# A change to a kernel

A Trainium2 kernel in Tile. Each change is traced through the code before it is run; then its result is given, and at the end why.

## The inputs

From the reference program:

~~~python
D_MODEL = 1024
BATCH = 1
SEQ = 512
DEPTH = 2
N_MIXERS = 4
HEAD_DIM = 64
ROPE_THETA = 500000.0
ROT_DIM = HEAD_DIM // 4
Q_BLOCK = 128
A_HEADS = 16
A_KV_HEADS = 4
A_WINDOW = 128
B_HEADS = 16
B_Q_RANK = 384
B_KV_RANK = 256
B_NOPE = 64
B_ROPE = 32
B_V = 64
C_HEADS = 16
C_KV_HEADS = 4
C_CMP_LEN = 32
C_CMP_STRIDE = 16
C_CMP_HIDDEN = 128
C_SEL_LEN = 64
C_N_SEL = 16
C_WINDOW = 512
D_HEADS = 8
D_SUB = 64
M_GROUPS = 4
M_PER_GROUP = 8
M_EXPERTS = M_GROUPS * M_PER_GROUP
M_TOPK = 2
M_HIDDEN = 512
LN_EPS = 1e-5
RMS_EPS = 1e-6
CTX_LEN = 256
GRID_W = 64
EPS = 1e-6
NEG_INF = -1e30
GLA_HEADS = 6
GLA_DK = 32
GLA_DV = 64
GLA_LOWRANK = 16
GLA_TAU = 16.0
GLA_CHUNK = 16
ROPE_BASE = 10000.0
SC_WIDTH = 256
SC_GROUPS = 4
NA_HEADS = 6
NA_DH = 64
NA_WIN_ROWS = 8
NA_WIN_COLS = 16
FFN_DIM = 2816
GLA_QK = GLA_HEADS * GLA_DK
GLA_V = GLA_HEADS * GLA_DV
NA_W = NA_HEADS * NA_DH
MIX_WIDTH = GLA_V + SC_WIDTH + NA_W
_drawn_inputs = setup_inputs
def setup_inputs(seed=0):
    out = dict(first_inputs(seed))
    for name, value in second_inputs(seed + 1).items():
        if name != "x":
            out[name + "_2"] = value
    return out
def setup_inputs(seed=0):
    import zlib
    import numpy as np
    out = dict(_drawn_inputs(seed))
    spreads = {}
    factors = {'a_sinks': 6.532,
     'b_q_norm': 8.0,
     'b_kv_norm': 7.293,
     'gla_wg2_fw_2': 2.717,
     'gla_bg_fw_2': 8.0,
     'gla_wg2_bw_2': 2.858,
     'gla_bg_bw_2': 8.0,
     'gla_norm_g_2': 6.408,
     'sc_conv_b_2': 8.0,
     'na_rpb_2': 64.0,
     'ffn_conv_b_2': 7.059,
     'norm_ffn_g_2': 2.954}
    for name, (base, spread) in spreads.items():
        noise = np.random.default_rng([zlib.crc32(name.encode()), seed]).standard_normal(out[name].shape)
        drawn = base * np.exp(spread * noise) if base else spread * noise
        out[name] = jnp.asarray(drawn.astype(out[name].dtype))
    for name, factor in factors.items():
        out[name] = (out[name] * factor).astype(out[name].dtype)
    return out
~~~

## The kernel

This version passes the check below. Parts that the changes do not touch are left out, as marked.

~~~python
import copy
from contextlib import ExitStack, contextmanager, nullcontext
import numpy as np
import concourse.bass as bass
import concourse.tile as tile
import concourse.bacc as bacc
from concourse import mybir
from concourse.bass_utils import run_bass_kernel_spmd
F32 = mybir.dt.float32
F32R = mybir.dt.float32r
BF16 = mybir.dt.bfloat16
I32 = mybir.dt.int32
# ... lines 13 to 16 left out
PSUM = bass.MemoryType.PSUM
NEG = -1e30
def shape_constants():
    p = np.arange(128)
    c = {}
    c["ident"] = np.eye(128)
    i, j = p[:, None], np.arange(256)[None, :]
    dist = 128 + i - j
    c["maskA"] = np.where((dist >= 0) & (dist < 128), 0.0, NEG)
    c["maskB"] = np.concatenate([np.zeros((128, 384)), np.where(p[None, :] <= p[:, None], 0.0, NEG)], 1)
    c["before"] = p[:, None] < p[None, :]
    c["ones"] = np.ones((128, 128))
    c["slot64"] = np.tile(np.arange(64), (128, 1))
# ... lines 30 to 35 stand in the diff
        ang = (np.arange(512, dtype=np.float32)[:, None] * inv[None, :]).astype(np.float64)
        cc = np.concatenate([np.cos(ang), np.cos(ang)], 1)
        ss = np.concatenate([-np.sin(ang), np.sin(ang)], 1)
        pk = lambda a: a.reshape(4, 128, rot).transpose(1, 0, 2).reshape(128, 4 * rot)
        return pk(cc), pk(ss)
    c["cosA"], c["sinA"] = rope(8, 16)
    c["cosB"], c["sinB"] = rope(16, 32)
    inv = (10000.0 ** (-np.arange(8) / 8)).astype(np.float32)
    t = np.arange(512)
    f = lambda a: (a.astype(np.float32)[:, None] * inv[None, :]).astype(np.float64)
    ang = np.concatenate([f(t // 64), f(t % 64)], 1)
    pk = lambda a: a.reshape(4, 128, -1).transpose(1, 0, 2).reshape(128, -1)
    c["cosC"], c["sinC"] = pk(np.repeat(np.cos(ang), 2, 1)), pk(np.sin(ang))
    same = (p[:, None] // 32) == (p[None, :] // 32)
    j, i = p[:, None], p[None, :]
    late, li = j % 32 >= 16, i % 32 >= 16
    c["Lf"] = np.where(same & li & late & (j <= i), 1, np.where(same & ~li & ~late & (j > i), -1, 0)) / 16.0
    c["Lb"] = np.where(same & ~li & ~late & (j >= i), 1, np.where(same & li & late & (j < i), -1, 0)) / 16.0
    c["half16"] = ((p[:, None] // 16) == np.arange(8)[None, :]) / 16.0
    c["chunk"] = (p[:, None] // 32) == np.arange(4)[None, :]
    c["half2"] = ((p[:, None] // 64) == np.arange(2)[None, :]) / 64.0
    e = np.zeros((128, 3, 128))
    for q in range(6):
        e[q, q // 2, 64 * (q % 2):64 * (q % 2) + 64] = 1
    c["spread6"] = e.reshape(128, 384)
    c["flip"] = p[:, None] + p[None, :] == 127
    col, cc = p[:, None] // 8, np.arange(31)[None, :]
    for nm, b, lo in (("na0", 0, 0), ("na1", 1, 8), ("na3", 3, 33)):
        q = 16 * b + col
# ... lines 65 to 71 stand in the diff
    p = np.arange(128)
    same = (p[:, None] // 32) == (p[None, :] // 32)
    f = np.where(same & (p[:, None] <= p[None, :]), -1, 0)
    b = np.where(same & (p[:, None] >= p[None, :]), -1, 0)
    return np.concatenate([f, f, b, b], 1).astype(np.int32)
CONSTS = shape_constants()
CONST_AT = {}
CONST_N = [0] * 5
for _k, _v in CONSTS.items():
    _g = 0 if _k == "ident" else 2 if _k in SECOND else 3 if _k in MOE else 4 if _k in MLA else 1
    CONST_AT[_k] = (_g, CONST_N[_g], _v.shape[1])
    CONST_N[_g] += _v.shape[1]
def packed_constants(g):
    return np.ascontiguousarray(np.concatenate([v for k, v in CONSTS.items() if CONST_AT[k][0] == g], 1))
def bcast_rows(ap, n, parts=128):
    return bass.AP(tensor=ap.tensor, offset=ap.offset, ap=[[0, parts], [1, n]])
class Net:
    def __init__(self, nc, tc, ins, ctx):
# ... lines 90 to 93 left out
        self.ident = self.c("ident")
        self.hp = self.pool(ctx, "hp", 1)
        self.wp = self.pool(ctx, "wp", 3)
        self.dp = self.pool(ctx, "dp", 1, space=bass.MemoryType.DRAM)
    def beside(self):
        b = copy.copy(self)
# ... lines 100 to 102 left out
    def pool(self, es, name, bufs, **kw):
        return es.enter_context(self.tc.tile_pool(name=name, bufs=bufs, side=self.side, reuse_waits="tile", **kw))
    def new_x(self):
        x = self.hp.tile([128, 4, 1024], F32, name="x", tag="x")
        return [x[:, t] for t in range(4)]
    def bank(self, tag, shape=(128, 512)):
        tag, bufs = self.banks.get(tag, (tag, 2))
        return self.pp.tile(list(shape), F32, name=tag, tag=tag, bufs=bufs)
    def load_consts(self, pool, g):
        self.cst[g] = pool.tile([128, CONST_N[g]], F32, name=f"cst{g}")
        self.dma(self.cst[g], self.ins[f"consts{g}"])
        if g == 2:
            self.andm = pool.tile([128, 4, 128], I32, name="andm")
            self.dma(self.andm, self.ins["masks"].rearrange("p (d i) -> p d i", d=4))
    def c(self, name):
        g, o, n = CONST_AT[name]
        return self.cst[g][:, o:o + n]
# ... lines 120 to 122 left out
    def granule(self, shape):
        return self.wp.tile(shape, F32, name="w", tag="w")
    def load_w(self, src, size=1024):
        nc = self.nc
        _, kc, n = src.shape
        step = max(1, min(kc, size // n))
        his, los = [], []
        for k0 in range(0, kc, step):
            k1 = min(kc, k0 + step)
            raw = self.granule([128, step, n])
# ... lines 133 to 137 left out
    def split_granule(self, raw, n):
        hi, lo = (self.whp.tile(list(raw.shape), F32R, name=f"w{a}", tag=f"w{a}") for a in "hl")
# ... lines 140 to 146 left out
    def stage(self, whp=0):
        with ExitStack() as es:
# ... lines 149 to 152 left out
            self.lp = self.pool(es, "lp", 2)
            yield
    def split(self, hi, lo, src):
        self.nc.scalar.copy(hi, src)
# ... lines 157 to 159 left out
        mm(ps, ah, bh, start=start, stop=False)
        mm(ps, ah, bl, start=False, stop=False)
        mm(ps, al, bh, start=False, stop=stop)
    def transpose_in(self, tiles, T):
# ... lines 164 to 166 left out
        for t, x in enumerate(tiles):
            for g in range(2):
                tp = self.bank("tp", [128, 4, 128])
                for k in range(4):
                    nc.tensor.transpose(tp[:, k], x[:, (4 * g + k) * 128:(4 * g + k + 1) * 128], self.ident)
# ... lines 172 to 174 left out
    def dense_tok(self, aT, w, tiles, kc, n, tag="mm"):
# ... lines 176 to 181 left out
    def rstd(self, var, eps, n=1):
        V = self.nc.vector
        p = var.shape[0]
        sm = lambda nm: self.sp.tile([128, n], F32, name=nm, tag=f"{nm}{n}", bufs=4)[:p]
        ve, y, b = sm("rs_v"), sm("rs_y"), sm("rs_b")
        V.tensor_scalar(ve, var, eps, None, op0=ALU.add)
        V.tensor_scalar(y.bitcast(I32), ve.bitcast(I32), -0.5, 1597463007.0, op0=ALU.mult, op1=ALU.add)
# ... lines 189 to 194 left out
    def ln_params(self, i, k):
        nc = self.nc
        gb = [self.granule([128, 1024]) for _ in range(2)]
# ... lines 198 to 200 left out
    def layer_norm(self, out, r, gb):
        nc = self.nc
        st = self.sp.tile([128, 2, 6], F32, name="ln_st")
        mv = self.sp.tile([128, 2], F32, name="ln_mv")
        for a in range(2):
            nc.vector.bn_stats(st[:, a], r[:, 512 * a:512 * a + 512])
        nc.vector.bn_aggr(mv, st)
        y = self.rstd(mv[:, 1:2], 1e-5)
        nb = self.sp.tile([128, 1], F32, name="ln_nb")
        nc.vector.scalar_tensor_tensor(nb, mv[:, 0:1], -1.0, y, op0=ALU.mult, op1=ALU.mult)
        nc.scalar.activation(out, r, AF.Identity, scale=y, bias=nb)
        nc.vector.tensor_tensor(out, out, gb[0], op=ALU.mult)
        nc.vector.tensor_tensor(out, out, gb[1], op=ALU.add)
    def rope_half(self, out, src, cos, sin, nh, rot, off):
# ... lines 215 to 218 left out
        bc = lambda a: a[:, None, :].to_broadcast([128, nh, a.shape[1]])
# ... lines 220 to 223 left out
    def swa(self, xt):
        with ExitStack() as es:
            self.psum(es, po=1)
            oT = self.pool(es, "oT", 1).tile([128, 8, 512], F32, name="oT")
            with self.stage(whp=5):
                self.load_consts(self.php, 1)
                self._swa(xt, oT)
            with self.stage(whp=8):
                return self.out_proj(oT, self.ins["a_w_o"][0], 0, lambda t: xt[t], lambda: xt)
    def _swa(self, xt, oT):
        nc, ins = self.nc, self.ins
        xT = self.transpose_in(xt, 512)
        w_in = ins["a_w_in"][0]
        wsl = lambda c0: w_in[:, c0:c0 + 512].rearrange("(k p) n -> p k n", p=128)
        sinks = self.sp.tile([128, 16], F32, name="sinks", bufs=1)
# ... lines 239 to 243 left out
        for t, ps in self.dense_tok(xT, w, range(4), 8, 512):
            kd = self.sp.tile([128, 4, 2, 64], F32, name="kd")
            pk = ps[:, :256].rearrange("p (h d) -> p h d", d=64)
            nc.scalar.copy(kd[:, :, 0, 16:], pk[:, :, 16:])
            self.rope_half(kd[:, :, 0], pk, tab("cosA", t, 16), tab("sinA", t, 16), 4, 16, 0)
            nc.scalar.copy(v[:, t], ps[:, 256:])
            nc.vector.tensor_copy(kd[:, :, 1], kd[:, :, 0])
            tp = self.bank("tp", [128, 4, 128])
            for h in range(4):
                nc.tensor.transpose(tp[:, h], kd[:, h].rearrange("p a d -> p (a d)"), self.ident)
            nc.scalar.copy(kT[:, :, t * 128:t * 128 + 128], tp)
        def q_slice(s):
            w = self.load_w(wsl(512 * s))
            qT = self.lp.tile([128, 4, 512], F32, name="qT")
            for t, ps in self.dense_tok(xT, w, range(4), 8, 512):
                q = self.sp.tile([128, 8, 64], F32, name="q")
                pq = ps.rearrange("p (h d) -> p h d", d=64)
                nc.scalar.copy(q[:, :, 16:], pq[:, :, 16:])
                self.rope_half(q, pq, tab("cosA", t, 16), tab("sinA", t, 16), 8, 16, 0)
                tp = self.bank("tp", [128, 4, 128])
                for h in range(4):
                    nc.tensor.transpose(tp[:, h], q[:, 2 * h:2 * h + 2].rearrange("p a d -> p (a d)"), self.ident)
                nc.scalar.copy(qT[:, :, t * 128:t * 128 + 128], tp)
            return qT
        def attend(s, qT, t):
            for hk in range(2):
# ... lines 270 to 273 left out
                pm = self.lp.tile([128, 4, 256], F32, name="pm")
# ... lines 275 to 313 left out
    def pv(self, pm, nh, nk, v_of, out):
# ... lines 315 to 317 left out
        for c in range(ncn):
            tp = self.bank("tp", [128, 4, 128])
            for g in range(nh):
                nc.tensor.transpose(tp[:, g], pm[:, g, 128 * c:128 * c + 128], self.ident)
            pT = self.lp.tile([128, 4, 128], F32, name="pT", bufs=2)
            (nc.scalar.copy if c % 2 else nc.vector.tensor_copy)(pT[:, :nh], tp[:, :nh])
            for g in range(nh):
                q = 64 * (g % 2)
                nc.tensor.matmul(po[q:q + 64, g // 2], v_of(g, c), pT[:, g], start=c == 0 and g < 2, stop=c == ncn - 1,
                                 skip_group_check=True)
        nc.scalar.copy(out, po)
    def out_proj(self, oT, w_o, i, x_in, x_out):
        nc = self.nc
        ws = [self.w_cols(w_o, c, 512) for c in (0, 512)]
        lnp = self.ln_params(i, 0)
        parts = self.token_parts(oT)
        xs = x_out()
        for t, x in enumerate(xs):
            src = x_in(t)
            for s, w in enumerate(ws):
                ps = self.bank("mm")
                for k in range(8):
                    self.mm3(ps, parts[t][0][:, k], parts[t][1][:, k], w[0][k], w[1][k], k == 0, k == 7)
# ... lines 341 to 346 stand in the diff
        for t in range(aT.shape[2] // 128):
            parts.append([self.lp.tile([128, 8, 128], F32R, name=f"c{a}", bufs=aT.shape[2] // 128) for a in "hl"])
            self.split(*parts[t], aT[:, :, 128 * t:128 * t + 128])
        return parts
    def reload(self, t):
        x = self.lp.tile([128, 1024], F32, name="xin", bufs=4)
        self.nc.sync.dma_start(x, self.xd[128 * t:128 * t + 128])
        return x
    def mla(self, xt):
        with ExitStack() as es:
            self.psum(es, sc=1, po=1)
            with ExitStack() as e2:
# ... lines 359 to 362 left out
                with self.stage(whp=4):
                    self.mla_down(xt, cT, kr)
# ... lines 365 to 367 left out
            with self.stage(whp=8):
                return self.out_proj(oT, self.ins["b_w_o"][0], 1, self.reload, self.new_x)
    def mla_down(self, xt, cT, kr):
        nc, ins = self.nc, self.ins
        xT = self.transpose_in(xt, 512)
        w_d = ins["b_w_down"][0]
        col = lambda nm, n: ins[nm][0].rearrange("(k p) -> p k", p=128)
        gains = self.sp.tile([128, 5], F32, name="gains", bufs=1)
# ... lines 376 to 379 left out
        for c0, n, k0, kn in ((0, 384, 0, 3), (384, 288, 3, 2)):
            w = self.load_w(w_d[:, c0:c0 + n].rearrange("(k p) n -> p k n", p=128))
            d = 128 * kn
            for t, ps in self.dense_tok(xT, w, range(4), 8, n):
                ss = self.sp.tile([128, 1], F32, name="ss")
                cn = self.lp.tile([128, 384], F32, name="cn")
# ... lines 386 to 393 left out
                for k in range(kn):
                    nc.tensor.transpose(tp[:, k], cn[:, 128 * k:128 * k + 128], self.ident)
# ... lines 396 to 401 left out
    def mla_heads(self, cT, kr, oT):
# ... lines 403 to 407 left out
        def heads_T(src, dst, t):
            tp = self.bank("tp", [128, 4, 128])
            for h in range(4):
                nc.tensor.transpose(tp[:96, h], src[:, h], self.ident)
            for a in range(2):
                nc.scalar.copy(dst[a][:, :, t * 128:t * 128 + 128], tp[:96, 2 * a:2 * a + 2])
        def project(s):
            qT = [self.lp.tile([96, 2, 512], F32, name="qTB", bufs=4) for _ in range(2)]
            kT = [self.lp.tile([96, 2, 512], F32, name="kTB", bufs=4) for _ in range(2)]
            v = self.lp.tile([128, 4, 256], F32, name="vB")
            w = self.load_w(w_ukv[:, 512 * s:512 * s + 512].rearrange("(k p) n -> p k n", p=128))
            for t, ps in self.dense_tok(ckv, w, range(4), 2, 512):
# ... lines 420 to 422 left out
                nc.vector.tensor_copy(kk[:, :, 64:], kr[:, t:t + 1].to_broadcast([128, 4, 32]))
                nc.scalar.copy(v[:, t].rearrange("p (h d) -> p h d", d=64), pk[:, :, 64:])
                heads_T(kk, kT, t)
            w = self.load_w(w_uq[:, 384 * s:384 * s + 384].rearrange("(k p) n -> p k n", p=128))
            for t, ps in self.dense_tok(cq, w, range(4), 3, 384):
                pq = ps.rearrange("p (h d) -> p h d", d=96)
                q = self.sp.tile([128, 4, 96], F32, name="qB")
                nc.scalar.copy(q[:, :, :64], pq[:, :, :64])
# ... lines 431 to 433 left out
        def attend(s, qT, kT, v):
            for a in range(2):
                for t in range(4):
                    nk = 128 * t + 128
                    mask = self.c("maskB")[:, 512 - nk:]
                    pm = self.lp.tile([128, 2, 512], F32, name="pmB")
# ... lines 440 to 448 left out
                            oT[:, 2 * s + a:2 * s + a + 1, t * 128:t * 128 + 128])
        qk = [project(0)]
        for s in range(4):
            if s < 3:
                qk.append(project(s + 1))
            attend(s, *qk[s])
    def moe(self, i, xt, y_rows, meanwhile):
# ... lines 456 to 462 stand in the diff
        V = nc.vector
        wr = self.lp.tile([128, 8, 36], F32, name="wr", bufs=1)
        with nc.allow_non_contiguous_dma(reason="router weights"):
            nc.sync.dma_start(wr[:, :, :4], ins["moe_w_group"][i].rearrange("(k p) n -> p k n", p=128))
            nc.sync.dma_start(wr[:, :, 4:], ins["moe_w_expert"][i].rearrange("(k p) n -> p k n", p=128))
        lg = sm([128, 4, 36], "lg")
        for t in range(4):
            xT = self.lp.tile([128, 8, 128], F32, name="xTr", tag="xg")
            for g in range(2):
                tp = self.bank("tp", [128, 4, 128])
                for k in range(4):
                    nc.tensor.transpose(tp[:, k], xt[t][:, (4 * g + k) * 128:(4 * g + k + 1) * 128], self.ident)
                (V.tensor_copy if g else nc.scalar.copy)(xT[:, 4 * g:4 * g + 4], tp)
# ... lines 476 to 479 left out
        bc = lambda a, n: a[:, :, None].to_broadcast([128, 4, n])
        row = lambda nm, n: self.c(nm)[:, None, :].to_broadcast([128, 4, n])
        def first_max(src, n, iota, out, mx):
            V.tensor_reduce(mx, src, axis=AX.X, op=ALU.max)
            key = sm([128, 4, n], f"key{n}")
            V.tensor_tensor(key, src, bc(mx, n), op=ALU.is_equal)
            V.scalar_tensor_tensor(key, key, -64.0, row(iota, n), op0=ALU.mult, op1=ALU.add)
            kmin = sm([128, 4], "kmin")
            V.tensor_reduce(kmin, key, axis=AX.X, op=ALU.min)
            V.tensor_tensor(out, key, bc(kmin, n), op=ALU.is_equal)
        gm, og, eg, gs = sm([128, 4], "gm"), sm([128, 4, 4], "og"), sm([128, 4, 4], "eg"), sm([128, 4], "gs")
        first_max(lg[:, :, :4], 4, "group4", og, gm)
        V.tensor_tensor(eg, lg[:, :, :4], bc(gm, 4), op=ALU.subtract)
        nc.scalar.activation(eg, eg, AF.Exp)
        V.tensor_reduce(gs, eg, axis=AX.X, op=ALU.add)
        el = sm([128, 4, 32], "el")
        V.tensor_scalar(og, og, 1.0, -NEG, op0=ALU.subtract, op1=ALU.mult)
        V.tensor_tensor(el.rearrange("p t (g e) -> p t g e", g=4), lg[:, :, 4:].rearrange("p t (g e) -> p t g e", g=4),
                        og[:, :, :, None].to_broadcast([128, 4, 4, 8]), op=ALU.add)
        M1, M2, v1, v2 = sm([128, 4, 32], "M1"), sm([128, 4, 32], "M2"), sm([128, 4], "v1"), sm([128, 4], "v2")
        first_max(el, 32, "expert32", M1, v1)
        V.scalar_tensor_tensor(el, M1, 3 * NEG, el, op0=ALU.mult, op1=ALU.add)
        first_max(el, 32, "expert32", M2, v2)
        W1, W2 = self.php.tile([128, 4], F32, name="W1"), self.php.tile([128, 4], F32, name="W2")
        V.tensor_tensor(v2, v2, v1, op=ALU.subtract)
        nc.scalar.activation(v2, v2, AF.Exp)
        V.scalar_tensor_tensor(v1, v2, 1.0, gs, op0=ALU.add, op1=ALU.mult)
        V.reciprocal(W1, v1)
        V.tensor_tensor(W2, W1, v2, op=ALU.mult)
        M = sm([128, 4, 32], "M")
        V.tensor_tensor(M, M1, M2, op=ALU.add)
        pr = self.bank("mm", [128, 5, 32])
        first = True
        for t in range(5):
            for u in range(min(t + 1, 4)):
                lhs = self.c("before") if u == t else self.c("ones")
                nc.tensor.matmul(pr[:, t], lhs, M[:, u], start=first, stop=t == 4 and u == 3, skip_group_check=True)
                first = False
# ... lines 518 to 521 left out
        V.tensor_scalar(ov, n_e, 64.0, None, op0=ALU.is_gt)
# ... lines 523 to 530 left out
        nov = sm([128, 1], "nov", I32)
        V.tensor_copy(nov, oe[:, 31:32])
        ob = sm([128, 32], "obx")
        V.tensor_tensor(ob, oe, ov, op=ALU.subtract)
        lt, R, tmp = sm([128, 4, 32], "lt"), sm([128, 4, 32], "R"), sm([128, 4, 32], "tmp")
        far = sm([128, 32], "far")
        bce = lambda a: a[:, None, :].to_broadcast([128, 4, 32])
        V.tensor_scalar(lt, rank, 64.0, None, op0=ALU.is_ge)
        V.tensor_scalar(far, ob, 64.0, 1984.0, op0=ALU.mult, op1=ALU.add)
        V.scalar_tensor_tensor(far, self.c("expert32"), -64.0, far, op0=ALU.mult, op1=ALU.add)
        V.tensor_tensor(R, lt, bce(far), op=ALU.mult)
        V.tensor_tensor(R, R, rank, op=ALU.add)
        V.scalar_tensor_tensor(R, row("expert32", 32), 64.0, R, op0=ALU.mult, op1=ALU.add)
        idx = []
        for nm, m in (("idx1", M1), ("idx2", M2)):
            V.tensor_tensor(tmp, R, m, op=ALU.mult)
            f = sm([128, 4], nm + "f")
            V.tensor_reduce(f, tmp, axis=AX.X, op=ALU.add)
            ix = self.php.tile([128, 4], I32, name=nm)
            V.tensor_copy(ix, f)
            idx.append(ix)
# ... lines 552 to 569 stand in the diff
            for k in range(8):
                for r, w in ((slice(0, 64), wg), (slice(64, 128), wu)):
                    nc.tensor.matmul(ps[r], xg[:, k], w[k], start=k == 0, stop=k == 7)
            hid = self.lp.tile([128, 512], F32, name="hid")
            nc.scalar.activation(hid[64:], ps[:64], AF.Silu)
            V.tensor_tensor(hid[64:], hid[64:], ps[64:], op=ALU.mult)
            tp = self.bank("tp", [128, 4, 64])
            for k in range(4):
                nc.tensor.transpose(tp[:, k], hid[64:, k::4], self.ident[64:, 64:])
            hT = self.lp.tile([128, 4, 64], F32, name="hT")
            V.tensor_copy(hT, tp)
            py = self.bank("mm")
            for k in range(4):
                for h in range(2):
# ... lines 584 to 598 stand in the diff
                for src, kk in ((w_g, 8), (w_u, 8), (w_d, 4)):
                    parts = []
                    for h in range(4):
                        w = stream([128, kk // 4, 4096 // kk])
                        nc.sync.dma_start(w, src[e].rearrange("(p k) f -> p k f", k=kk)[:, h * kk // 4:(h + 1) * kk // 4])
                        parts += [w[:, k] for k in range(kk // 4)]
                    ws.append(parts)
                y = self.lp.tile([128, 512], F32, name="y")
                expert(xg[:, :, 64 * j:64 * j + 64], *ws, y)
                for h in range(2):
                    nc.gpsimd.dma_start(y_rows[64 * e:64 * e + 64, 512 * h:512 * h + 512], y[64 * h:64 * h + 64])
        meanwhile()
# ... lines 611 to 613 left out
        with tc.For_i(0, n_over, 1):
            V.tensor_scalar(tau, tau, 1.0, None, op0=ALU.add)
            ind, tmp1, eid, obe = sm([128, 32], "ind"), sm([128, 32], "tmp1"), sm([128, 1], "eid"), sm([128, 1], "obe")
            V.tensor_scalar(ind, ob, tau, None, op0=ALU.is_le)
            V.scalar_tensor_tensor(ind, oe, tau, ind, op0=ALU.is_gt, op1=ALU.mult)
            V.scalar_tensor_tensor(tmp1, ind, 1.0, self.c("expert32"), op0=ALU.mult, op1=ALU.mult, accum_out=eid)
            V.scalar_tensor_tensor(tmp1, ind, 1.0, ob, op0=ALU.mult, op1=ALU.mult, accum_out=obe)
            rko = sm([128, 4, 1], "rko")
            for t in range(4):
                V.scalar_tensor_tensor(tmp1, ind, 1.0, rkm[:, t], op0=ALU.mult, op1=ALU.mult, accum_out=rko[:, t])
# ... lines 624 to 630 stand in the diff
                view = src.rearrange("l e (p h k) f -> (l e p h) (k f)", h=4, k=kk // 4)
                for h in range(4):
                    V.scalar_tensor_tensor(fi, eid, 128.0, self.c("part"), op0=ALU.mult, op1=ALU.add)
                    V.tensor_scalar(fi, fi, 4.0, float(4 * 32 * 128 * i + h), op0=ALU.mult, op1=ALU.add)
                    wi = self.sp.tile([128, 1], I32, name="wi")
                    V.tensor_copy(wi, fi)
                    w = stream([128, 1024])
                    nc.gpsimd.indirect_dma_start(out=w, out_offset=None, in_=view,
                                                 in_offset=bass.IndirectOffsetOnAxis(ap=wi[:, :1], axis=0))
                    w = w.rearrange("p (k f) -> p k f", k=kk // 4)
                    parts += [w[:, k] for k in range(kk // 4)]
                ws.append(parts)
            y = self.lp.tile([128, 512], F32, name="y")
            expert(xg[:, :, :64], *ws, y)
            V.scalar_tensor_tensor(fi, tau, 128.0, self.c("half_row"), op0=ALU.mult, op1=ALU.add)
            V.tensor_scalar(fi, fi, 4096.0, None, op0=ALU.add)
            yi = self.sp.tile([128, 1], I32, name="yi")
            V.tensor_copy(yi, fi)
            nc.gpsimd.indirect_dma_start(out=y_rows.rearrange("r (h c) -> (r h) c", h=2),
# ... lines 650 to 668 stand in the diff
        with ExitStack() as es:
            self.psum(es)
            wp = self.pool(es, "adw", 4)
            lp = self.pool(es, "adp", 1)
            cc = lp.tile([128, 8, 2], F32, name="cc")
            for r, nm in enumerate(("c_2", "c_ctx_2")):
                src = ins[nm] if nm == "c_ctx_2" else ins[nm][0]
                with nc.allow_non_contiguous_dma(reason="two small vectors"):
                    nc.sync.dma_start(cc[:, :, r], src.rearrange("(p k) -> p k", k=8))
            sT = lp.tile([128, 8, 32], F32, name="sT")
            nc.vector.memset(sT, 0.0)
            nc.scalar.activation(sT[:, :, :2], cc, AF.Silu)
            for l in range(2):
                w = ins["w_ada_2"][l].rearrange("(p k) n -> p k n", k=8)
                for b in range(3):
# ... lines 684 to 694 left out
                    row = lp.tile([128, 512], F32, name="row")
                    cols = [slice(c, c + 512) for c in range(2048 * b, 2048 * b + 2048, 512)]
                    for q, c in enumerate(cols):
                        self.dma(row[32 * q:32 * q + 32], bcast_rows(ins["b_ada_2"][l, c], 512, 32))
                    nc.vector.tensor_tensor(row, ps, row, op=ALU.add)
                    for q, c in enumerate(cols):
# ... lines 701 to 703 left out
    def columns(self, l):
        nc, ins = self.nc, self.ins
        with ExitStack() as es:
# ... lines 707 to 709 left out
            rows = lambda ap: ap.rearrange("(a p) -> a p", p=128)
            nc.vector.memset(pr, 0.0)
            cw, sw = ins["ffn_conv_w_2"][l], ins["sc_conv_w_2"][l]
            for nm, src in (("mix", ins["norm_mix_g_2"][l]), ("ffn", ins["norm_ffn_g_2"][l]), ("cw0", cw[0]), ("cw1", cw[1]),
# ... lines 714 to 716 left out
                self.dma(pr[a:a + src.shape[0] // 128, q], rows(src))
# ... lines 718 to 721 left out
            for st in range(2):
                m = rows(self.mod[l, st])
# ... lines 724 to 726 left out
            for q in range(2):
                nc.tensor.transpose(ps[:, q], pr[:, q], self.ident)
            nc.tensor.transpose(ps[:, 2, :64], mr, self.ident[:64, :64])
# ... lines 730 to 747 left out
    def modulated(self, pool, xs, st, which):
        nc = self.nc
        T = 128 * len(xs)
        xh = pool.tile([128, 8, T], F32R, name="xTh", tag="xTh")
        xl = pool.tile([128, 8, T], F32R, name="xTl", tag="xTl")
        for t, x in enumerate(xs):
            y = self.token_rstd(x)
            for g in range(2):
# ... lines 756 to 758 left out
                for k in range(4):
                    nc.tensor.transpose(tp[:, k], xn[:, 128 * k:128 * k + 128], self.ident)
# ... lines 761 to 770 left out
    def t2k(self, shape):
        return self.lp.tile(shape, F32, name="t2k", tag="t2k", bufs=4 if self.side == "left" else 3)
# ... lines 773 to 785 left out
        ps = self.bank("mm")[:n, :T]
# ... lines 787 to 794 left out
    def mixer(self, l, st, xs=None, src=None, dst=None):
# ... lines 796 to 800 left out
        with ExitStack() as es:
# ... lines 802 to 806 left out
            with ExitStack() as e2:
                self.g6 = self.pool(e2, "g6", 8 if lat else 6)
                self.gp = self.pool(e2, "gp", 2)
                self.ends = self.gp.tile([128, 1728 if lat else 192], F32, name="ends", bufs=1)
# ... lines 811 to 815 left out
                with ExitStack() as e3:
                    xp = self.pool(e3, "xTp", 1)
                    self.lp = self.pool(e3, "lp", 2)
                    if lat:
                        xT = self.modulated(xp, xs, st, 0)
# ... lines 821 to 830 left out
                with ExitStack() as e3:
                    self.lp = self.pool(e3, "lp", 2)
# ... lines 833 to 838 left out
                if not lat:
                    for o, a in ((0, self.sfin), (192, self.kcT), (960, self.cv)):
                        n = a.shape[1] * a.shape[2]
                        self.dma(self.ctx_out[l][:, o:o + n].rearrange("p (a b) -> p a b", a=a.shape[1]), a)
            if last:
                return
            with ExitStack() as e2:
                if lat:
                    self.whp = self.pool(e2, "whp", 8)
                    self.lp = self.pool(e2, "lp", 2)
                    return self.add_gated(self.reload, self.new_x, ins["w_out_2"][l], l, st)
                xs = self.rows_in(e2, src)
                self.wp = self.pool(e2, "bw", 2)
                self.whp = self.pool(e2, "whp", 2)
                self.lp = self.pool(e2, "lp", 1)
                self.add_gated(lambda t: xs[t], lambda: xs, ins["w_out_2"][l], l, st)
                self.rows_out(dst, xs)
    def rows_in(self, es, src):
        xp = self.pool(es, "xp", 1)
        xs = [xp.tile([128, 1024], F32, name=f"xc{t}") for t in range(src.shape[0] // 128)]
        for t, x in enumerate(xs):
            self.dma(x, src[128 * t:128 * t + 128])
        return xs
    def rows_out(self, dst, xs):
        for t, x in enumerate(xs):
            self.dma(dst[128 * t:128 * t + 128], x)
    def add_gated(self, x_in, x_out, w_src, l, st):
        nc = self.nc
        g = self.lp.tile([128, 1024], F32, name="grow", bufs=1)
# ... lines 868 to 874 left out
        xs, src = x_out(), [x_in(t) for t in range(len(parts))]
        todo = [(t, c) for t in range(len(parts)) for c in range(0, 1024, n)]
        for t, c in todo if lat else sorted(todo, key=lambda a: a[1]):
# ... lines 878 to 884 left out
            nc.vector.tensor_tensor(xs[t][:, c:c + n], src[t][:, c:c + n], y, op=ALU.add)
        return xs
    def in_heads(self, l, w_in, xT, T, lat, last):
        nc, V = self.nc, self.nc.vector
        nt = T // 128
        g6 = lambda nm, shape, dt=F32: self.g6.tile(shape, dt, name=nm, tag="g6")
# ... lines 891 to 920 left out
        for t, ps in self.dense_tok(xT, w, range(nt), 8, 384):
# ... lines 922 to 932 left out
        for t, ps in self.dense_tok(xT, w, range(nt), 8, 416):
# ... lines 934 to 940 left out
        nc, V = self.nc, self.nc.vector
# ... lines 942 to 961 left out
        for j, ps in chunks(O["nav"], 384):
# ... lines 963 to 968 left out
        for j, ps in chunks(O["nak"], 384):
# ... lines 970 to 973 left out
        for j, ps in chunks(O["naq"], 384):
            nc.scalar.activation(grid(self.nqT[:, j]), psg(ps), AF.Copy, scale=0.125)
        self.rT = g6("rT", [128, 3, T])
        for j, ps in chunks(O["r"], 384):
            nc.scalar.activation(self.rT[:, j], ps, AF.Silu)
        hold = {}
        for c, ps in chunks(O["b"], 768):
# ... lines 981 to 1002 left out
    def pv_head(self, pm, vs, po, par):
        nc = self.nc
        for a in range(0, len(vs), 4):
            part = vs[a:a + 4]
# ... lines 1007 to 1013 left out
    def na(self, l):
        nc, V = self.nc, self.nc.vector
        pad = self.rpb_padded(l)
        for b in range(4):
# ... lines 1018 to 1027 left out
            for j in range(3):
                po = self.bank("po", [128, 128])
                for par in range(2):
                    h = 2 * j + par
                    rows = slice(64 * par, 64 * par + 64)
# ... lines 1033 to 1065 left out
    def ctx_attention(self, T):
        nc, V = self.nc, self.nc.vector
        for t in range(T // 128):
            for j in range(3):
                po = self.bank("po", [128, 128])
                for par in range(2):
                    h = 2 * j + par
                    rows = slice(64 * par, 64 * par + 64)
# ... lines 1074 to 1087 left out
        nc, V = self.nc, self.nc.vector
# ... lines 1089 to 1093 left out
        V.scalar_tensor_tensor(self.z, self.z, 0.0, e, op0=ALU.min, op1=ALU.subtract)
    def gla(self, l, T, lat, last):
        nc, V = self.nc, self.nc.vector
        nt, nch = T // 128, T // 32
        g6 = lambda nm, shape: self.g6.tile(shape, F32, name=nm, tag="g6")
        one = lambda nm, shape: self.sp.tile(shape, F32, name=nm, tag=f"{nm}{nt}", bufs=1)
# ... lines 1100 to 1104 left out
        two = lambda a: a[:, None, :].to_broadcast([128, 2, 192])
        d2 = lambda a: a.rearrange("p (d f) -> p d f", d=2)
        for t in range(nt):
            q, k = qk[:, t, :192], qk[:, t, 192:]
            pb = self.bank("sc")
            for d, nm in enumerate(("Lf", "Lb")):
# ... lines 1111 to 1125 left out
            for src, dst, cp in ((qd, qdT, nc.scalar.copy), (ki[:, t], kiT, V.tensor_copy)):
                tp = self.bank("tp", [128, 4, 128])
                for b in range(3):
                    nc.tensor.transpose(tp[:, b], src[:, 128 * b:128 * b + 128], self.ident)
# ... lines 1130 to 1136 left out
        X = self.gp.tile([128, 3, nch, 64], F32, name="X", bufs=1)
        state = lambda j: X[:, :, j] if j >= 0 else self.sfin if lat else None
        for t in range(nt):
            vm = []
            for c in (0, 2):
                vm.append(g6("vm", [128, 2, 384]))
                for n in range(2):
                    V.tensor_scalar(vm[-1][:, n], vv[:, t], self.c("chunk")[:, c + n:c + n + 1], None, op0=ALU.mult)
            for d in range(2):
# ... lines 1146 to 1153 left out
                for rows, b in ((slice(0, 128), 2 * d), (half, 1)):
                    dst = X[rows, b, j:j + 4]
                    nc.scalar.copy(dst if d == 0 else dst[:, ::-1], pu[rows, b - d])
# ... lines 1157 to 1167 left out
        for rows, b, o in ((slice(0, 128), 0, 0), (slice(0, 64), 1, 0), (slice(64, 128), 1, 1), (slice(0, 128), 2, 1)):
            nc.gpsimd.tensor_copy(dn[rows, b], se[rows, b, o:o + nch])
        for t in range(nt):
            def scores(g):
                rows = slice(32 * g, 32 * g + 32)
                pa = self.bank("sc", [128, 4, 128])
                for b in range(3):
                    nc.tensor.matmul(pa[:, b], kiT[rows, t, b], qdT[rows, t, b], start=True, stop=True)
                am = self.gp.tile([128, 3, 128], F32, name="am")
                V.tensor_tensor(am.bitcast(I32), pa[:, :3].bitcast(I32), self.andm[:, g // 2:g // 2 + 3], op=ALU.bitwise_and)
# ... lines 1178 to 1180 left out
            def intra(po, g, am):
                for b in range(3):
                    h = (4 * b + g) % 6
                    nc.tensor.matmul(out(po, 4 * b + g), vv[:, t, 64 * h:64 * h + 64], am[:, b], start=b == 0, stop=False,
                                     skip_group_check=True)
            def inter(po, g):
                for n in range(4):
                    for a in range(g, 12, 4):
                        j = 4 * t + n if a < 6 else nch - 1 - 4 * t - n
                        if state(j - 1) is not None:
                            cols = slice(32 * n, 32 * n + 32)
                            rows = slice(32 * g, 32 * g + 32)
                            nc.tensor.matmul(out(po, a)[:, cols], state(j - 1)[rows, a // 4], qdT[rows, t, a // 4, cols],
                                             start=False, stop=False, skip_group_check=True)
# ... lines 1195 to 1200 left out
            V.tensor_tensor(q4, q4, dn[:, :, 4 * t:4 * t + 4, None].to_broadcast([128, 3, 4, 32]), op=ALU.mult)
            for g in (0, 1):
                inter(po, g)
            nc.scalar.copy(oT, po)
# ... lines 1205 to 1210 left out
    def gla_norm(self, T):
        nc, V = self.nc, self.nc.vector
# ... lines 1213 to 1216 left out
        ss = self.sp.tile([128, 4, 6], F32, name="gss", bufs=1)
# ... lines 1218 to 1225 left out
        for t in range(nt):
            ps = self.bank("tp")
            nc.tensor.transpose(ps[:6, :128], y[:, 6 * t:6 * t + 6], self.ident)
# ... lines 1229 to 1234 left out
    def ffn(self, l, st, xs=None, rows=None):
        nc, V, ins = self.nc, self.nc.vector, self.ins
# ... lines 1237 to 1240 left out
        with ExitStack() as es:
# ... lines 1242 to 1245 left out
            if not lat:
                xs = self.rows_in(es, rows)
                self.wp = self.pool(es, "bw", 3)
            self.whp = self.pool(es, "whp", 6 if lat else 3)
            self.lp = self.pool(es, "lp", 2)
            xT = self.modulated(php, xs, st, 2)
# ... lines 1252 to 1254 left out
            for g0 in range(0, 22, size):
                G = min(size, 22 - g0)
                gT = [php.tile([128, size, T], F32R, name=f"gT{a}", tag=f"gT{a}") for a in "hl"]
                for j in range(g0, g0 + G):
                    ws = []
                    for k0 in range(0, 8, kn):
                        raw = self.granule([128, kn, 256])
# ... lines 1262 to 1265 left out
                        ws.append(self.split_granule(raw, kn))
# ... lines 1267 to 1273 left out
                    for h in range(2):
                        f = self.lp.tile([128, T], F32, name="cv", tag=f"cv{h}")
                        i = 22 * h + j
                        self.conv3(f, up[h], self.pc("cw0", i), self.pc("cw1", i), self.pc("cw2", i), self.pc("cb", i), T)
                        y.append(f)
# ... lines 1279 to 1281 left out
                for s in range(4):
                    c = slice(256 * s, 256 * s + 256)
                    w = self.load_w(w_dn[128 * g0:128 * (g0 + G), c].rearrange("(k p) n -> p k n", p=128), 256 * kn)
                    for t, ps in self.dense_tok(gT, w, range(nt), G, 256, tag="dn"):
                        yg = self.t2k([128, 256])
                        V.tensor_tensor(yg, ps, grow[:, c], op=ALU.mult)
                        V.tensor_tensor(xs[t][:, c], xs[t][:, c], yg, op=ALU.add)
            if not lat:
                self.rows_out(rows, xs)
            elif l == 0:
                self.rows_out(self.xd, xs)
    def whole(self, out):
        nc, ins = self.nc, self.ins
        xs = self.new_x()
        for t in range(4):
            nc.sync.dma_start(xs[t], ins["x"][0, 128 * t:128 * t + 128])
        y_rows = self.dp.tile([3072, 1024], F32, name="y_rows")
# ... lines 1299 to 1301 left out
        self.xd = self.dp.tile([512, 1024], F32, name="xd")
        xc = self.dp.tile([256, 1024], F32, name="xctx")
        b = self.beside()
        with ExitStack() as es:
            z = b.pool(es, "z", 1).tile([128, 1024], F32, name="z")
            nc.gpsimd.memset(z, 0.0)
            for r in range(2048, 3072, 128):
                nc.gpsimd.dma_start(y_rows[r:r + 128], z)
        def first():
            b.ada()
            b.columns(0)
            b.mixer(0, 1, src=ins["ctx_2"][0], dst=xc)
        def then():
            b.ffn(0, 1, rows=xc)
# ... lines 1316 to 1324 stand in the diff
        with self.stage():
            g = self.php.tile([128, 1024], F32, name="fg")
            nc.sync.dma_start(g, bcast_rows(ins["final_norm_g_2"], 1024))
            for t in range(4):
                y = self.token_rstd(xs[t])
                o = self.lp.tile([128, 1024], F32, name="fo")
                nc.vector.scalar_tensor_tensor(o, xs[t], y, g, op0=ALU.mult, op1=ALU.mult)
# ... lines 1332 to 1337 left out
def kernel(**inputs):
    nc = bacc.Bacc("TRN2", target_bir_lowering=False, num_devices=1)
    arrays = {n: np.ascontiguousarray(inputs[n]) for n in INPUTS}
    arrays.update({f"consts{g}": packed_constants(g) for g in range(5)})
    arrays["masks"] = shape_masks()
    ins = {n: nc.dram_tensor(f"in_{n}", a.shape, mybir.dt.from_np(a.dtype), kind="ExternalInput").ap()
# ... lines 1344 to 1349 left out
~~~

## The check

Each version is built for the chip and then run in the instruction-level simulator with its race detector on. The run must end, and the outputs must be finite and agree with the reference within bounds. A version can fail by a data race, a semaphore race, a deadlock, NaN or inf, wrong values, a read of memory that it has not written, or a refusal by the build. The simulator fills memory that was never written with NaN and refuses most reads of bytes that still belong to an earlier tile. Tile gives a tile its slot at its first write; tiles of one tag take their slots in the order in which the code first writes them, while other ready work may be reordered; a deadlock over slots is found when the kernel is built.

## Change 1, to the kernel above

~~~diff
--- before.py
+++ after.py
@@ -30,6 +30,7 @@
     c["group4"] = np.tile(np.arange(4), (128, 1))
     c["expert32"] = np.tile(np.arange(32), (128, 1))
     c["part"] = p[:, None]
+    c["token"] = 128 * np.arange(4)[None, :] + p[:, None]
     c["half_row"] = (2 * (p % 64) + p // 64)[:, None]
     def rope(half, rot):
         inv = (1.0 / (500000.0 ** (np.arange(half) * (2.0 / rot)))).astype(np.float32)
@@ -65,7 +66,7 @@
         s0 = np.clip(q - 8, 0, 48)
         c[nm] = np.where((lo + cc >= s0) & (lo + cc < s0 + 16), 0.0, NEG)
     return {k: v.astype(np.float32) for k, v in c.items()}
-MOE = ("before", "ones", "slot64", "group4", "expert32", "part", "half_row")
+MOE = ("before", "ones", "slot64", "group4", "expert32", "part", "token", "half_row")
 MLA = ("maskB", "cosB", "sinB")
 SECOND = ("cosC", "sinC", "Lf", "Lb", "half16", "chunk", "half2", "spread6", "flip", "na0", "na1", "na3")
 def shape_masks():
@@ -341,6 +342,7 @@
                 c = slice(512 * s, 512 * s + 512)
                 nc.vector.scalar_tensor_tensor(x[:, c], src[:, c], 4 ** 0.25, ps, op0=ALU.mult, op1=ALU.add)
             self.layer_norm(x, x, lnp)
+            nc.sync.dma_start(self.xd[128 * t:128 * t + 128], x)
         return xs
     def token_parts(self, aT):
         parts = []
@@ -456,7 +458,7 @@
         with ExitStack() as es, self.stage():
             self.psum(es)
             self.load_consts(self.php, 3)
-            self._moe(i, xt, y_rows, meanwhile)
+            return self._moe(i, xt, y_rows, meanwhile)
     def _moe(self, i, xt, y_rows, meanwhile):
         nc, ins, tc = self.nc, self.ins, self.tc
         sm = lambda shape, nm, dt=F32: self.sp.tile(shape, dt, name=nm, tag=nm, bufs=1)
@@ -552,18 +554,32 @@
         rkm = self.php.tile([128, 4, 32], F32, name="rkm")
         V.scalar_tensor_tensor(rkm, rank, 1.0, M, op0=ALU.add, op1=ALU.mult)
         V.tensor_scalar(rkm, rkm, -1.0, None, op0=ALU.add)
-        def gather(rk, n):
-            oh = self.lp.tile([128, 4, 2, 64], F32, name="oh")
-            V.tensor_tensor(oh[:, :, :n], self.c("slot64")[:, None, None, :].to_broadcast([128, 4, n, 64]),
-                            rk[:, :, :, None].to_broadcast([128, 4, n, 64]), op=ALU.is_equal)
+        def slots(rks, n):
+            ps = self.bank("tp")
+            for a, rk in enumerate(rks):
+                oh = self.lp.tile([128, 4, 2, 64], F32, name="oh")
+                V.tensor_tensor(oh[:, :, :n], self.c("slot64")[:, None, None, :].to_broadcast([128, 4, n, 64]),
+                                rk[:, :, :, None].to_broadcast([128, 4, n, 64]), op=ALU.is_equal)
+                for t in range(4):
+                    nc.tensor.matmul(ps[:64 * n, a:a + 1], oh[:, t, :n].rearrange("p a b -> p (a b)"),
+                                     self.c("token")[:, t:t + 1], start=a == 0 and t == 0, stop=t == 3, skip_group_check=True)
+            ix = self.sp.tile([128, 4], I32, name="slots", bufs=4)
+            V.tensor_copy(ix[:64 * n, :len(rks)], ps[:64 * n, :len(rks)])
+            return ix
+        ring = self.new_x()
+        def rows_of(ix, n):
+            rows = ring.pop(0)
+            ring.append(rows)
+            nc.gpsimd.indirect_dma_start(out=rows[:n], out_offset=None, in_=self.xd,
+                                         in_offset=bass.IndirectOffsetOnAxis(ap=ix[:n], axis=0))
+            return rows
+        def turn(rows, n):
             xg = self.lp.tile([128, 8, 128], F32, name="xg")
             for g in range(2):
                 ps = self.bank("tp", [128, 4, 128])
                 for k in range(4):
-                    for t in range(4):
-                        nc.tensor.matmul(ps[:, k, :64 * n], xt[t][:, 4 * g + k::8],
-                                         oh[:, t, :n].rearrange("p a b -> p (a b)"), start=t == 0, stop=t == 3)
-                (V.tensor_copy if g else nc.scalar.copy)(xg[:, 4 * g:4 * g + 4, :64 * n], ps[:, :, :64 * n])
+                    nc.tensor.transpose(ps[:, k, :n], rows[:n, 4 * g + k::8], self.ident[:n, :n])
+                (V.tensor_copy if g else nc.scalar.copy)(xg[:, 4 * g:4 * g + 4, :n], ps[:, :, :n])
             return xg
         def expert(xg, wg, wu, wd, y):
             ps = self.bank("sc")
@@ -584,15 +600,20 @@
                     nc.tensor.matmul(py[64 * h:64 * h + 64], hT[:, k], wd[k][:, 512 * h:512 * h + 512], start=k == 0,
                                      stop=k == 3)
             nc.scalar.copy(y, py)
+        def wide(shape):
+            return self.lp.tile(shape, F32, name="wx", tag="wx", bufs=11)
         def stream(shape):
             self.nstream += 1
-            if self.nstream % 14 < 3:
-                return self.granule(shape)
-            return self.lp.tile(shape, F32, name="wx", tag="wx", bufs=11)
+            return self.granule(shape) if self.nstream % 14 < 3 else wide(shape)
         self.nstream = -1
         w_g, w_u, w_d = ins["moe_w_gate"][i], ins["moe_w_up"][i], ins["moe_w_down"][i]
+        ixs = [slots([rkm[:, :, 2 * p:2 * p + 2] for p in range(a, a + 4)], 2) for a in range(0, 16, 4)]
+        ahead = lambda p: rows_of(ixs[p // 4][:, p % 4:p % 4 + 1], 128)
+        rows = [ahead(p) for p in range(3)]
         for p in range(16):
-            xg = gather(rkm[:, :, 2 * p:2 * p + 2], 2)
+            if p < 13:
+                rows.append(ahead(p + 3))
+            xg = turn(rows[p], 128)
             for j in range(2):
                 e = 2 * p + j
                 ws = []
@@ -624,7 +645,7 @@
             V.tensor_tensor(obe, obe, tau, op=ALU.subtract)
             V.tensor_scalar(obe, obe, 64.0, -64.0, op0=ALU.mult, op1=ALU.add)
             V.tensor_scalar(rko, rko, obe, None, op0=ALU.add)
-            xg = gather(rko, 1)
+            xg = turn(rows_of(slots([rko], 1)[:, 0:1], 64), 64)
             fi, ws = sm([128, 1], "fi"), []
             for src, kk in ((ins["moe_w_gate"], 8), (ins["moe_w_up"], 8), (ins["moe_w_down"], 4)):
                 parts = []
@@ -650,19 +671,23 @@
                                          out_offset=bass.IndirectOffsetOnAxis(ap=yi[:, :1], axis=0), in_=y, in_offset=None)
         alpha = 4 ** 0.25
         lnp = self.ln_params(i, 1)
+        xs = self.new_x()
         for t in range(4):
+            x = wide([128, 1024])
+            nc.sync.dma_start(x, self.xd[128 * t:128 * t + 128])
             ys = []
             for k in range(2):
-                y = stream([128, 1024])
+                y = wide([128, 1024])
                 nc.gpsimd.indirect_dma_start(out=y, out_offset=None, in_=y_rows,
                                              in_offset=bass.IndirectOffsetOnAxis(ap=idx[k][:, t:t + 1], axis=0))
                 ys.append(y)
             r = ys[0]
             nc.scalar.activation(r, r, AF.Copy, scale=W1[:, t:t + 1])
-            V.scalar_tensor_tensor(r, xt[t], alpha, r, op0=ALU.mult, op1=ALU.add)
+            V.scalar_tensor_tensor(r, x, alpha, r, op0=ALU.mult, op1=ALU.add)
             V.scalar_tensor_tensor(r, ys[1], W2[:, t:t + 1], r, op0=ALU.mult, op1=ALU.add)
-            self.layer_norm(xt[t], r, lnp)
-            nc.sync.dma_start(self.xd[128 * t:128 * t + 128], xt[t])
+            self.layer_norm(xs[t], r, lnp)
+            nc.sync.dma_start(self.xd[128 * t:128 * t + 128], xs[t])
+        return xs
     OFF = dict(qk=0, v=384, r=800, b=1184, c=1440, xh=1696, naq=1952, nak=2336, nav=2720)
     def ada(self):
         nc, ins = self.nc, self.ins
@@ -1316,9 +1341,9 @@
             b.columns(1)
             b.mixer(1, 1, src=xc)
         xs = self.swa(xs)
-        self.moe(0, xs, y_rows, first)
+        xs = self.moe(0, xs, y_rows, first)
         xs = self.mla(xs)
-        self.moe(1, xs, y_rows, then)
+        xs = self.moe(1, xs, y_rows, then)
         for l in range(2):
             xs = self.mixer(l, 0, xs)
             self.ffn(l, 0, xs)
~~~

### Trace

1. Hunks in order.
- `shape_constants` gains `token`, [128,4], value 128·t+p. `MOE` lists it, so group 3 grows by 4 columns (16 bytes per partition).
- `out_proj` adds a sync DMA of each normalised `x` to `self.xd[128t:128t+128]`.
- `moe` returns `_moe`'s value.
- `gather` is replaced by `slots` (tag `tp` bank, `oh`, a new `slots` I32 tile with 4 buffers), `rows_of` (indirect DMA from `xd` into a slice of `ring`, tag `x`) and `turn` (transposes into `xg`).
- `stream` is split to expose `wide`. The pair loop gets gathers three pairs ahead.
- The overflow loop uses the same three helpers, `slots` with n=1, `rows_of` and `turn` with n=64.
- The tail writes a second `new_x` tile, reads the residual back from `xd`, and takes its `y` tiles from `wide`.
- `whole` rebinds `xs` after both `moe` calls.

2. Constant `token`. At that point `p` is `np.arange(128)`, so `128 * np.arange(4)[None, :] + p[:, None]` has shape [128,4]. The group is chosen by `_k in MOE`, and `CONST_AT` and `packed_constants` both follow the order of `CONSTS`, so the position in the `MOE` tuple is irrelevant. The values 0..511 are exact in fp32. `load_consts(self.php, 3)` writes them before `_moe` reads them.

3. The `xd` store in `out_proj`. Does the name exist? `self.xd = self.dp.tile(...)` stands in `whole` before `self.swa(xs)`. In `swa`, `x_in` and `x_out` both return `xt`; rows t are stored after the affine multiply and add of `layer_norm(x, x, lnp)`. In `mla`, `x_in` is `reload`, which reads rows 128t..128t+127, and the store of trip t writes the same rows afterwards. Trip t+1 reloads different rows. Both go through the DRAM tile `xd`, so read-then-write is a tracked dependency and does not rest on DMA queue order, which the Trainium skill's DMA page says gives none. After `mla`, `xd` holds the new x, which the second `moe` needs.

4. `slots`, first call: four `rks`, n=2. `oh[:, :, :2]` is 1 where slot64 equals `rkm`. `rkm` is `(rank+1)*M-1`, so an unchosen token gives -1 and matches no slot, and a rank of 64 or more matches none either. Each slot therefore has at most one token. The matmul takes `oh[:, t, :2]` flattened to [128,128] as stationary and `token[:, t:t+1]`, [128,1], as moving, both fp32 in SBUF with K=128. The output is `ps[:128, a:a+1]`: the token number, or 0 for an empty slot.

5. Do the four columns in one bank disturb each other? a=0,t=0 has start true and clears the bank's bits over all four quadrants. a=0,t=1..3 accumulate on column 0. a=1,t=0 has start false and finds column 1's bit clear, so it overwrites; t=1..3 accumulate. a=3 ends likewise. This is the Trainium skill's PSUM idiom of one `first_mm` with disjoint columns. For n=1 the output is `ps[:64, 0:1]`, two quadrants, with start on the first matmul. The copy reads exactly `[:64*n, :len(rks)]`, all of it written, and fp32 to int32 of a whole number loses nothing.

6. Slots of tag `slots`. Four tiles are made before the pairs: pairs 0-3, 4-7, 8-11 and 12-15. The overflow loop makes a fifth tile, which takes the first tile's slot. That tile's last reader is the gather of pair 3, earlier in program order, so no cycle arises. Two `tp` banks and two `oh` buffers also turn over, since each is consumed within its own call.

7. `ring = self.new_x()`: pool `hp` has one buffer, and `xt` sits in it. Is `xt` read later? The remaining printed reads are the router transposes, before `ring`. The old gather matmuls, the residual `xt[t]` and the final layer norm into `xt[t]` are all gone. The `out_proj` stores also read that tile, and are earlier. The first gather thus waits on finished work only. Lines 476 to 479 and 518 to 530 are left out, but lie before `ring`. Nothing printed in `first` or `then` calls `new_x`: the context mixer uses `rows_in`, and so does the context `ffn`.

8. Ring rotation. Gathers 0,1,2 fill slices 0,1,2. p=0 gathers 3 into slice 3, then turns slice 0. p=1 gathers 4 into slice 0, just turned. p=7 gathers 10 into slice 2, last turned at p=6, and turns slice 3. p=12 gathers 15 into slice 3, last turned at p=11. p=13..15 gather nothing. After 16 pops the next slice is 0, last read at p=12. Could a gather overwrite a slice being transposed? The transposes are traced readers of the same tile, so the write waits for them. In `For_i` the body is traced once with slice 0, and the back edge is a full barrier.

9. Gather addressing. `ixs[p // 4][:, p % 4:p % 4 + 1]` is [128,1], and for p=5 it is column 1 of tile 1, built from `rkm[:, :, 10:12]`; right. Partitions 0-63 are expert 2p and 64-127 expert 2p+1, matching `xg[:, :, 64*j:64*j+64]`. Indices lie in 0..511 and `xd` has 512 rows of 1024. `in_=self.xd` has the same form as the use of `y_rows`, with an unsliced DRAM tile. All 512 rows were stored by `out_proj`, so the gather depends on all four stores. A repeated source index 0 is legal in a gather; the uniqueness rule concerns scatter destinations.

10. Empty slots used to give zeros and now give token 0's row. Does this leak? Their outputs land in `y_rows` rows that no `idx1` or `idx2` names, because each names a real token's rank. Results stay finite.

11. `turn`. `rows[:n, 4*g + k::8]` is [n,128] with identity [n,n], and goes to `ps[:, k, :n]`. Feature 8p+(4g+k) lands on partition p, as the old stationary `xt[t][:, 4*g + k::8]` placed it, so weights viewed as `(p k)` still match. At n=64, partitions 64-127 of `rows` are not read, only `ps[:, :, :64]` is copied, and `expert` takes `xg[:, :, :64]`. The operands are fp32 in SBUF, starting at partition 0.

12. Overflow loop. `slots([rko], 1)` gets `rko` as [128,4,1]; the broadcast `rk[:, :, :, None]` fits n=1. `[:, 0:1]`, then `[:64]`, reads only written index entries. `nstream` runs from 384 to 395 there as before: three granules at 392-394 and nine `wx` tiles within 11.

13. Tail. `xs = self.new_x()` is first written by `layer_norm(xs[0], ...)`, after the last ring reader. Each t takes three `wide` tiles, 12 against 11 slots; the twelfth reuses a tile already released. `lnp` holds two of three granules and no third is requested. `x` loads `xd` rows t before the store of rows t. The residual is the block's input, as `xt[t]` was. Every overflow gather of `xd` precedes these stores.

14. Results used later. `_moe` returns `xs`, and `moe` and `whole` pass it on. `mla` transposes it and reloads from `xd`, which holds the same data; the first mixer does the same. Space grows by the 16-byte constants and four tiny index tiles; the pool totals cannot be formed.

15. Weighing: the riskiest new access is the indirect read of `xd` into `ring`, which shares the sole `x` slot. It is closed by `self.dma`-independent facts: the tracked stores `nc.sync.dma_start(self.xd[...], x)` and the absence of any later `xt` read. Residual doubt lies in space and in the builder's treatment of the gather source. No fault was met, so a pass is forecast.

Verdict before the run: it passes the check (chance of passing: 85 in 100).

### Result

The version passed the check.

## Why change 1 passed

A near version deadlocked:

~~~text
DeadlockException: Deadlock detected!
Tile wh_13251 (needed by I-13253, InstTensorCopy from kernel.py::157) is waiting for a slot of tag 'wh' (without tag= or offset=, a tile's tag is its name) of pool 'whp' (bufs=3); all of that tag's slots are held by wh_13230, wh_13237, wh_13244.
Tile w_13331 (needed by I-13332, InstDMACopy from kernel.py::123) is waiting for a slot of tag 'w' (without tag= or offset=, a tile's tag is its name) of pool 'bw' (bufs=3); all of that tag's slots are held by w_13248, w_13317, w_13324.
[cut]
~~~

From that version to this one:

~~~diff
--- before.py
+++ after.py
@@ -601,9 +601,9 @@
                                      stop=k == 3)
             nc.scalar.copy(y, py)
+        def wide(shape):
+            return self.lp.tile(shape, F32, name="wx", tag="wx", bufs=11)
         def stream(shape):
             self.nstream += 1
-            if self.nstream % 14 < 3:
-                return self.granule(shape)
-            return self.lp.tile(shape, F32, name="wx", tag="wx", bufs=11)
+            return self.granule(shape) if self.nstream % 14 < 3 else wide(shape)
         self.nstream = -1
         w_g, w_u, w_d = ins["moe_w_gate"][i], ins["moe_w_up"][i], ins["moe_w_down"][i]
@@ -674,9 +674,9 @@
         xs = self.new_x()
         for t in range(4):
-            x = stream([128, 1024])
+            x = wide([128, 1024])
             nc.sync.dma_start(x, self.xd[128 * t:128 * t + 128])
             ys = []
             for k in range(2):
-                y = stream([128, 1024])
+                y = wide([128, 1024])
                 nc.gpsimd.indirect_dma_start(out=y, out_offset=None, in_=y_rows,
                                              in_offset=bass.IndirectOffsetOnAxis(ap=idx[k][:, t:t + 1], axis=0))
~~~

The place most likely to break is the tail's slots, and `x = wide([128, 1024])` with `y = wide([128, 1024])` keeps it right. `nstream` starts at -1. 32 experts take 12 values each (0 to 383), and the once-traced overflow body takes 384 to 395.

In the near version the tail called `stream` 3 times per t, giving 396 to 407. Modulo 14 these are 4 to 13, then 0 and 1. So at t=3 both `y` tiles (406, 407) became granules of tag `w`. `lnp` already holds two of the three buffers of `wp` until the last layer norm. The first `y` takes the third, and is released only after `V.scalar_tensor_tensor(r, ys[1], ...)`, which needs the second. That is a cycle. The kernel before the change made 8 calls, 396 to 403, residues 4 to 11, all `wx`.

The rule comes from the code's counts and the message's form: a tile waits while all slots of its tag are held. The printed lines name `bw` and `whp` with `bufs=3`, the context `ffn`'s pools. They are likely work stalled behind the cycle in `wp`; no entry for `wp` stands in the printed part of the message. With `wide`, 12 tiles rotate through 11 `wx` slots, and the twelfth waits only for the finished t=0 tile.

The trace in hindsight. The forecast was right. Step 13 decided it: two of three granules are held by `lnp`, no third is requested, and 12 `wide` tiles share 11 slots. It did not count what `stream` would have returned there (406 and 407 as granules), and step 15 ranked the indirect gather as the riskiest access instead.

Recounted, `nstream` 384 to 395 with granules at 392 to 394 and nine `wx` holds, as do the ring slices in step 8 and the slot reuse in step 6. 

Step 7 names left-out lines that stand before `ring`, but passes over lines 611 to 613, which are also left out and stand after it; that no read of `xt` hides there cannot be read from the print. Step 14 could not form the space totals. The result settles the doubts about space and about the builder's treatment of the gather source for this build; it settles nothing about the chip.

To carry over. When a change adds calls to a helper that picks its pool by a running counter, recount the counter at every later call. Check that tiles needed together do not land in a tag whose slots are already held by tiles that outlive them.
